# A change to a kernel

A Trainium2 kernel in raw Bass. Each change is traced through the code before it is run; then its result is given, and at the end why.

## The inputs

From the reference program:

~~~python
D_MODEL = 1024
BATCH = 1
SEQ = 256
DEPTH = 2
MEM_LEN = 256
GRID_W = 64
CHUNK = 128
Q_BLOCK = 128
EPS = 1e-6
GM_GROUPS = 4
GM_GROUP_DIM = 128
GM_WIDTH = GM_GROUPS * GM_GROUP_DIM
HEAD_DIM = 64
N_Q_HEADS = 8
N_KV_HEADS = 2
Q_PER_KV = N_Q_HEADS // N_KV_HEADS
ATT_WIDTH = N_Q_HEADS * HEAD_DIM
KV_WIDTH = N_KV_HEADS * HEAD_DIM
ROPE_THETA = 10000.0
MIX_WIDTH = GM_WIDTH + ATT_WIDTH
IN_WIDTH = 2 * GM_WIDTH + ATT_WIDTH + 2 * KV_WIDTH
SPLITS = (GM_WIDTH, 2 * GM_WIDTH, 2 * GM_WIDTH + ATT_WIDTH, 2 * GM_WIDTH + ATT_WIDTH + KV_WIDTH)
X_HEADS = 4
X_HEAD_DIM = D_MODEL // X_HEADS
N_EXPERTS = 16
EC_FACTOR = 2
EXPERT_FF = 1024
RWKV_HEADS = 8
RWKV_HEAD_DIM = 64
RWKV_DIM = RWKV_HEADS * RWKV_HEAD_DIM
DECAY_LORA = 64
ICLR_LORA = 64
GATE_LORA = 128
LNX_EPS = 64e-5
MLA_HEADS = 8
QK_NOPE_DIM = 64
QK_ROPE_DIM = 32
V_HEAD_DIM = 64
Q_LORA_RANK = 256
KV_LORA_RANK = 128
NEG_INF = -1e30
FFN_DIM = 2816
CONV_WIDTH = 3
NORM_EPS = 1e-6
MAX_POS_OFFSET = 1024
def setup_inputs(seed=0):
    out = dict(first_inputs(seed))
    for name, value in second_inputs(seed + 1).items():
        if name != "x":
            out[name + "_2"] = value
    return out
def setup_inputs(seed=0):
    import zlib
    import numpy as np
    out = dict(_drawn_inputs(seed))
    spreads = {}
    factors = {'xattn_norm_g': 4.088,
     'attn_norm_2': 2.767,
     'iclr_base_2': 2.971,
     'lnx_w_2': 6.483,
     'lnx_b_2': 6.608,
     'q_norm_2': 8.0,
     'kv_norm_2': 7.12,
     'conv_b_2': 3.676,
     'final_norm_2': 7.883,
     'ffn_norm_2': 2.969}
    for name, (base, spread) in spreads.items():
        noise = np.random.default_rng([zlib.crc32(name.encode()), seed]).standard_normal(out[name].shape)
        drawn = base * np.exp(spread * noise) if base else spread * noise
        out[name] = jnp.asarray(drawn.astype(out[name].dtype))
    for name, factor in factors.items():
        out[name] = (out[name] * factor).astype(out[name].dtype)
    return out
~~~

## The kernel

This version passes the check below. Parts that the changes do not touch are left out, as marked.

~~~python
import math
import numpy as np
import concourse.bass as bass
from concourse import mybir
from concourse.alu_op_type import AluOpType as ALU
F32 = mybir.dt.float32
F32R = mybir.dt.float32r
I32 = mybir.dt.int32
ACT = mybir.ActivationFunctionType
AX = mybir.AxisListType
P = 128
D = 1024
KD = D // P
T = 256
NT = T // P
L = 2
EPS = 1e-6
BANK = 512
GM_W, GM_G = 512, 4
NQ, NKV, HD = 8, 2, 64
HEADS_QK = NQ + NKV
XH, XD = 4, 256
E, CAP, FF = 16, 32, 1024
# ... lines 24 to 31 left out
MH = 8
# ... lines 33 to 35 left out
NF = FFN // P
# ... lines 37 to 56 left out
EXPERT_SLABS = [E - 2 if s < GATE_SLOTS else E - 1 if s == LAST_SLOT else E for s in range(SLOTS)]
# ... lines 58 to 63 left out
    [((4 + i) % SLOTS, 2) for i in range(NUP)] + [((4 + NUP + i) % SLOTS, 1) for i in range(NDN)])
H_OUT2, HALVES2 = 8, 12
W_IN2, W_LAT, W_GATES, W_ORW, W_OMLA, W_OUT2, W_UP, W_DN = 0, 4, 5, 9, 10, 11, 13, 13 + NUP
CONST_COLS = {}
# ... lines 68 to 74 stand in the diff
        CONST_COLS[name] = (at, width)
        at += width
    return at
NCONST = _const_layout()
def constants():
    c = np.zeros((P, NCONST), np.float32)
    def put(name, value):
        at, width = CONST_COLS[name]
        c[:, at:at + width] = np.asarray(value, np.float32).reshape(-1, width)
    i = np.arange(P)
    put("ident", np.eye(P))
    put("head_sum", i[:, None] // 64 == i[None, :] // 64)
    put("ones", np.ones((P, P)))
    n = HD // 4
    freqs = np.exp(-math.log(10000.0) * np.arange(n, dtype=np.float32) / n).astype(np.float32)
    t = np.arange(T)
    ang = np.concatenate([(t // 64).astype(np.float32)[:, None] * freqs, (t % 64).astype(np.float32)[:, None] * freqs], 1)
# ... lines 92 to 97 stand in the diff
    r, s = r % CH, np.arange(CH)[None, :]
    put("low16", (s < r) & (r // 16 == s // 16))
    put("up16", (r < s) & (r // 16 == s // 16))
    put("low32x", r // 16 == s // 16 + 1)
    put("up32", r < s)
    put("eye32", r == s)
    put("eye64", i[:, None] % HD == np.arange(HD)[None, :])
    put("scan", np.broadcast_to((t % CH != 0), (P, T)))
    put("freq", np.broadcast_to(np.power(np.float32(10000.0), -np.arange(0, PE_D, 2, dtype=np.float32) / PE_D), (P, PE_D // 2)))
    eps = np.full(64, EPS)
    eps[32:52] = 64 * EPS
    put("neg_half", np.full((P, 1), -0.5))
    put("kk_eps", np.full((P, 1), 1e-12))
    put("lnx_eps", np.full((P, 1), LNX_EPS))
    put("eps", np.broadcast_to(eps, (P, 64)))
    return c
def _layout(items):
    cols, at = {}, 0
# ... lines 116 to 119 left out
PAR1, SOON1 = _layout((("mix_g", 8), ("x_g", 8), ("ffn_g", 8), ("branch_g", 8), ("b_s", GM_G), ("router", KD * E)))
PAR2, SOON2 = _layout((("attn_g", 8), ("ffn_g", 8), ("mu", 14), ("decay_base", 4), ("iclr_base", 4), ("k_k", 4),
# ... lines 122 to 138 left out
def lay_out(a):
    soon1 = np.concatenate([
        columns(a["mix_norm_g"]), columns(a["xattn_norm_g"]), expert_rows(a["ffn_norm_g"]),
        columns(np.reshape(a["branch_norm_g"], (L, 2 * GM_W))), np.swapaxes(a["gm_b_s"], 1, 2),
        expert_rows(a["w_router"])], axis=2)
    late1 = np.concatenate([
        np.asarray(a["gm_w_s"]).transpose(0, 3, 1, 2).reshape(L, P, GM_G * P),
        rows(a["gm_v_norm_g"]), rows(a["q_norm_g"]), rows(a["k_norm_g"])], axis=2)
    soon2 = np.concatenate([
# ... lines 148 to 150 left out
        columns(np.reshape(a["conv_w_2"], (L, 3 * FFN))), columns(a["conv_b_2"])], axis=2)
    late2 = np.concatenate([
        np.concatenate([a["w_decay_up_2"], a["w_iclr_up_2"]], axis=1), np.asarray(a["w_gate_up_2"])], axis=2)
    soon = np.zeros((2 * L + 1, P, SOON), np.float32)
    soon[0:L, :, 0:SOON1], soon[L:2 * L, :, 0:SOON2] = soon1, soon2
    fix = np.concatenate([columns(a["mem_norm_g"]), columns(a["final_norm_g"]), rows(np.asarray(a["final_norm_g"])[None])[0],
                          rows(np.asarray(a["final_norm_2"])[None])[0]], axis=1)
# ... lines 158 to 162 left out
def group(name, pre=(), first=(), mid=(), second=(), post=()):
    GROUPS[name] = (pre, first, mid, second, post)
group("mem", pre=[("mem_loaded", 16 * NT)])
group("ident", pre=[("ident_loaded", 16)])
# ... lines 167 to 171 left out
    group(n, pre=[(n, c)])
# ... lines 173 to 184 left out
      first=[("h1_rstd", 1), ("k_rstd", 1), ("q_rstd", 1), ("v_rstd", 1), ("br_rstd", 1), ("h2_rstd", 1), ("h3_rstd", 1)],
# ... lines 186 to 188 left out
      first=[("h1_mean", 1), ("k_mean", 1), ("q_mean", 1), ("v_mean", 1), ("br_mean", 1), ("h2_mean", 1), ("h3_mean", 2)],
# ... lines 190 to 224 left out
group("mem_pe", first=[("xq_full", 4), ("xv0_full", 2), ("xs_full", 2), ("xv1_full", 2), ("xpT_full", 4), ("xo_full", 4)])
group("mem_act", first=[("xq_cols", 4), ("xv0_rows", 2), ("xs_exp", NT * XH), ("xv1_rows", 2), ("xpT_a", 2), ("xo_cols_a", 4)])
group("memk_pe", first=[("xk_full", 4)])
group("memk_act", first=[("xk_cols", 3)])
# ... lines 229 to 240 stand in the diff
group("rope_dve", pre=[("rope_ang", 1)])
group("rope_act", mid=[("rope_set", 2)])
for n, c in (("rw_full", 7), ("kk_full", 2), ("lat_full", 2), ("lora_full", 4), ("kk_root", 2), ("kk_sq", 1), ("kk_unit", 1), ("lat_rows", 2)):
    group(n, second=[(n, c)])
group("rw_act", second=[("rw_scaled", 14), ("lora_in", 1), ("lora_sig", 8), ("decays", 3)])
group("rw_dve", second=[("mu_set", 1), ("rw_cols", 14), ("log_w", 1), ("log_c", 4), ("c_less", 1)])
for n, c in (("pair_in", 4), ("tok_T", 8), ("tok_a", 8), ("prod_full", 7), ("prod_masked", 9), ("inv_full", 11), ("inv_a", 5),
# ... lines 248 to 251 left out
    group(n, second=[(n, c)])
# ... lines 253 to 282 left out
    def at(self, signal, l, k=None):
        sem, base, per, at, n = self.of[signal]
        k = n if k is None else k
        return sem, l * per + (base + at) + k
    def prev(self, signal, l):
        sem, base, per, at, n = self.of[signal]
# ... lines 289 to 293 left out
def allocate(nc, ctx):
# ... lines 295 to 301 left out
    m.xn = sb("xn", NT, D)
    hT_at = -(-nc.sbuf_base // 32) * 32
    m.hT = sb("hT", KD, T)
# ... lines 305 to 315 left out
    m.ps = ctx.enter_context(nc.psum_tensor("ps", [P, 8, BANK], F32))
# ... lines 317 to 319 left out
    m.at, m.prev = m.s.at, m.s.prev
    def const(name):
        at, width = CONST_COLS[name]
        return m.con[:, at:at + width]
    m.const = const
    m.ident = const("ident")
    def par(cols, name):
        at, width = cols[name]
        return m.par[:, at:at + width]
    m.par1 = lambda name: par(PAR1, name)
# ... lines 330 to 353 left out
    m.xqT, m.xv = view(KD, T, at=base), view(NT, D)
    m.xp, m.xpT = view(NT, XH, T), view(NT, XH, T)
    m.mem_rows = view(NT, D, at=16384)
    m.first_gate = view(GATE_SLOTS, 4, D, at=base)
# ... lines 358 to 363 stand in the diff
    m.onehot, m.gated = view(NT, CAP), view(NT, P)
    m.tokT, m.gu, m.sil, m.hid = view(KD, CAP), view(BANK), view(4, 64), view(4, 2, CAP)
    m.pick, m.dn = view(T), view(2, BANK)
    m.R, m.K, m.V = view(PAIRS, T, at=0), view(PAIRS, T), view(PAIRS, T)
# ... lines 368 to 372 left out
    flat = m.xn[:, :, :].rearrange("p t d -> p (t d)")
# ... lines 374 to 377 left out
    names = ("X", "D", "ID", "DT")
# ... lines 379 to 383 left out
    m.S = view(NCH - 2, PAIRS, HD, at=9536)
# ... lines 385 to 392 left out
    m.kmT = m.xn[:, :, :].rearrange("p t (h b) -> p (t h) b", b=T)
    m.pm = (view(MH, P, at=after_lat + 2 * PAIRS * T), m.hT[:, :, :])
    m.pmT = m.xn[:, :, :].rearrange("p t (h k b) -> p (t h) k b", k=2, b=P)
# ... lines 396 to 415 left out
    m.fin2 = m.hT[:, 0:4, :].rearrange("p k n -> p (k n)")
# ... lines 417 to 423 left out
def act_high_columns(m, act, dst, gain, full, base, done, banks=range(4)):
    for b in banks:
        act.wait_ge(full, base + b + 1)
        for k in (2 * b, 2 * b + 1):
            m.nc.scalar.activation(dst[:, k, :], m.ps[:, b, (k % 2) * T:(k % 2 + 1) * T], ACT.Copy,
                                   scale=gain[:, k:k + 1]).then_inc(done, 1)
# ... lines 430 to 437 left out
        ins = m.nc.tensor.matmul(out, lhs[a], rhs[b], start=start and i == 0, stop=stop and i == 2)
# ... lines 439 to 441 left out
def act_squares(m, act, src, junk, sums, scale, done):
    for s, j, c in zip(src, junk, sums):
        m.nc.scalar.activation(j, s, ACT.Square, scale=scale, accum_out=c).then_inc(done, 1)
def pe_columns(m, src, full, banks=range(4), cols=lambda k: slice(k * P, (k + 1) * P), freed=None):
    for b in banks:
        for k in range(2):
            for t in range(NT):
                ins = m.nc.tensor.transpose(m.ps[:, b, k * T + t * P:k * T + (t + 1) * P], src[:, t, cols(2 * b + k)], m.ident)
# ... lines 450 to 456 left out
def act_columns(m, act, dst, gain, full, base, done):
    for b in (0, 1):
        act.wait_ge(full, base + b + 1)
        for k in (2 * b, 2 * b + 1):
            m.nc.scalar.activation(dst[:, k, :], m.ps[:, b, (k % 2) * T:(k % 2 + 1) * T], ACT.Copy,
                                   scale=gain[:, k:k + 1]).then_inc(done, 1)
# ... lines 463 to 472 left out
    ins = None
# ... lines 474 to 479 left out
    ins = None
    for i, k in enumerate(ks):
        ins = m.nc.tensor.matmul(out, w[:, k, c:c + P], rhs[:, k, :], start=i == 0, stop=i == len(ks) - 1)
    return ins
def sync_start(m, sp):
    for s in range(SLOTS):
        sp.sem_inc(m.free[s], 1)
    sp.dma_start(m.ident, m.d["consts"][:, 0:P]).then_inc(m.s("ident_loaded"), 16)
# ... lines 488 to 504 left out
def gpsimd_rstd(m, pool, l, name, squares, c, width, eps):
    at = CONST_COLS["eps"][0] + eps
# ... lines 507 to 510 left out
    m.nc.gpsimd.tensor_tensor(out, out, m.const("neg_half").to_broadcast([P, width]), ALU.pow).then_inc(m.s(name + "_rstd"), 1)
def gpsimd_rstd_halves(m, pool, l, name, squares):
    eps = CONST_COLS["eps"][0]
    first, second, sums, out = m.stat[:, 0:2], m.stat[:, 2:4], m.stat[:, 66:68], m.stat[:, 64:66]
# ... lines 515 to 520 left out
    m.nc.gpsimd.tensor_tensor(out, sums, m.const("neg_half").to_broadcast([P, NT]), ALU.pow).then_inc(m.s(name + "_rstd"), 1)
# ... lines 522 to 574 left out
    def into_slots(first, names, e, held, parts=2):
# ... lines 576 to 617 left out
    first, i = ((W_IN1, q // 2) if q < H_OUT else (W_OUT1, q - H_OUT) if q < H_XQ else
                (W_XQ, (q - H_XQ) // 2) if q < H_XV else (W_XV, (q - H_XV) // 2) if q < H_XO else (W_XO, q - H_XO))
# ... lines 620 to 626 left out
    at = IN_HALF[q] * size if first == W_IN1 else buffer * size if first == W_XV else 0
# ... lines 628 to 633 left out
def tensor_first(m, pe, l):
    nc, ps, at = m.nc, m.ps, m.at
    mm = nc.tensor.matmul
# ... lines 637 to 645 left out
    def into_residual(first, q0, cols, half_cols, full, next_columns):
        for j in range(4):
            nh, kh = j // 2, j % 2
# ... lines 649 to 665 left out
    release = []
    def free_released(ins):
        ins.then_inc(used(release.pop()), 1)
# ... lines 669 to 683 left out
        for half in halves:
# ... lines 685 to 688 left out
    for half in range(2):
# ... lines 690 to 740 left out
    def probability_columns(t):
        pe.wait_ge(*at("sc_exp", l, NQ * (t + 1)))
        for b in range(4):
            for j in (2 * b, 2 * b + 1):
                for kt in range(2):
                    ins = nc.tensor.transpose(ps[:, score_bank(t) + b, (j % 2) * T + kt * P:(j % 2) * T + (kt + 1) * P],
                                              m.p[:, j, kt * P:(kt + 1) * P], m.ident)
            ins.then_inc(m.s("pT_full"), 1)
    def attended(t):
        pe.wait_ge(*at("pT_a", l, 2 * (t + 1)))
        pe.wait_ge(*at("pT_d", l, 2 * (t + 1)))
        for j in range(NQ):
            h = 4 * (j // 2 % 2) + 2 * (j % 2) + j // 4
            for kt in range(2):
                c = NQ * HD + NKV * HD + (h // 4) * HD
                ins = mm(ps[:, score_bank(t), h * HD:(h + 1) * HD], m.pT[:, j, kt, :], m.raw[:, kt, c:c + HD],
# ... lines 757 to 769 left out
    w_s = m.par1("w_s")
    for t in range(NT):
        for g in range(GM_G):
            ins = mm(ps[:, 5 + t, g * P:(g + 1) * P], w_s[:, g * P:(g + 1) * P], m.vg[:, t, g * P:(g + 1) * P],
# ... lines 774 to 782 left out
    pe_columns(m, m.xn, m.s("br_T"))
# ... lines 784 to 791 left out
    for j in range(2):
        for i in (2 * j, 2 * j + 1):
            w = parts(H_XQ + i, T)
            for c in range(2):
                for k in range(KD):
                    start, ins = exact(m, ps[:, 4 + i, c * T:(c + 1) * T], [a[:, k, c * P:(c + 1) * P] for a in w],
                                       [a[:, k, :] for a in columns], k == 0, k == KD - 1)
                    if release:
                        free_released(start)
            ins.then_inc(m.s("xq_full"), 1)
        release.append(W_XQ + j)
    def memory_values(j):
# ... lines 804 to 806 left out
        for half in range(2):
            w = parts(H_XV + 2 * j + half, BANK)
            for t in range(NT):
                for k in range(4):
# ... lines 811 to 813 left out
                    if release:
                        free_released(start)
# ... lines 816 to 819 left out
        release.append(W_XV + j)
    memory_values(0)
    pe.wait_ge(*at("xq_cols", l))
    for t in range(NT):
        for h in range(XH):
            for k in range(2):
                ins = mm(ps[:, 4 + 2 * t + h // 2, (h % 2) * T:(h % 2 + 1) * T], m.xqT[:, 2 * h + k, t * P:(t + 1) * P],
                         m.xkT[:, 2 * h + k, :], start=k == 0, stop=k == 1)
                if release:
                    free_released(ins)
# ... lines 830 to 832 left out
    for b in range(4):
        mt = b // 2
        for i in range(2):
            for t in range(NT):
                ins = nc.tensor.transpose(ps[:, 4 + b, i * T + t * P:i * T + (t + 1) * P],
                                          m.xp[:, t, 2 * (b % 2) + i, mt * P:(mt + 1) * P], m.ident)
# ... lines 839 to 842 left out
    for c in range(KD):
        h = c // 2
        for mt in range(2):
            ins = mm(ps[:, c // 2, (c % 2) * T:(c % 2 + 1) * T], m.xv[:, mt, c * P:(c + 1) * P], m.xpT[:, mt, h, :],
                     start=mt == 0, stop=mt == 1)
        if c % 2:
            ins.then_inc(m.s("xo_full"), 1)
    into_residual(W_XO, H_XO, "xo_cols_d", 2, "out2_full", lambda: next_columns("x_attended", "h3_T", (0,), expert_cols))
    tensor_experts(m, pe, l, release, free_released, next_columns)
# ... lines 852 to 878 stand in the diff
    ins.then_inc(s("top_T"), 1)
# ... lines 880 to 892 stand in the diff
        down = (w[4], m.second_down if second else w[5])
        gate_up = [m.first_gate[:, i] if own_gate and i < GATE_SLOTS else w[i] for i in range(4)]
        def slab_landed(s):
            if s == LAST_SLOT:
# ... lines 897 to 901 left out
                pe.wait_ge(m.landed[s], l * LANDED1_LAYER[s] + (LANDED1[s] + 16) + e * 16)
                if second and s == GATE_SLOTS:
                    pe.wait_ge(*at("second_up_rows_loaded", l))
            elif own_gate:
# ... lines 906 to 915 stand in the diff
                i = 2 * (g // 2) + k // 4
                if k % 4 == 0 and g % 2 == 0:
                    slab_landed(i)
                ins = mm(ps[32 * g:32 * g + CAP, 1, :], m.tokT[:, k, :],
# ... lines 920 to 925 stand in the diff
            gather(n + 1)
        pe.wait_ge(m.s("gu_rows"), n)
        for c in range(4):
            ins = nc.tensor.transpose(ps[:, 0, c * P:(c + 1) * P], m.gu[:, c::4], m.ident)
# ... lines 930 to 935 stand in the diff
            pe.wait_ge(s("tok_cols"), n + 1)
        for half in range(2):
            slab_landed(4 + half)
            for nh in range(2):
                for c in range(4):
                    ins = mm(ps[32 * c:32 * c + CAP, 2 + nh, :], m.hid[:, c, half, :],
                             down[half][:, c, nh * BANK:(nh + 1) * BANK], start=half == 0, stop=half == 1)
# ... lines 943 to 946 left out
        for nh in range(2):
            pe.wait_ge(m.s("dn_rows_a" if nh == 0 else "dn_rows_d"), n)
            for t in range(NT):
                ins = mm(ps[:, 4 + 2 * nh + t, :], m.pick[:, t * P:(t + 1) * P], m.dn[:, nh, :], start=False, stop=True,
                         skip_group_check=True)
                if nh == 0 and t == 0 and not second:
                    ins.then_inc(m.free[5], 1)
            if last:
# ... lines 955 to 960 stand in the diff
    with pe.Fori(3, E - 1) as e:
        expert(e)
    expert(E - 1, last=True)
def norm_squares(m, act, x_ready, done, junk=None):
    sem, count = x_ready
    for t in range(NT):
        act.wait_ge(sem, count - (NT - 1 - t))
        act_squares(m, act, [m.x[:, t, :]], [(m.xn if junk is None else junk)[:, t, :]], [m.stat[:, t:t + 1]], D ** -0.5, done)
def two(bank):
    return bank.rearrange("p (a b) -> p a b", b=T)
S_MAX, S_SUM, S_INV = 128, 144, 160
S_XMAX, S_XSUM, S_XINV = 176, 184, 192
S_RMAX, S_RSUM, S_RINV = 200, 202, 204
S_XSCALE = 224
S_BOTH = 226
def scalar_first(m, act, l):
    nc, ps, at, s = m.nc, m.ps, m.at, m.s
    go = nc.scalar.activation
    col = lambda c: m.stat[:, c:c + 1]
    def high_columns(dst, src, gain):
        return go(dst, src, ACT.Copy, scale=gain)
# ... lines 982 to 993 left out
    act_high_columns(m, act, m.hT_hi1, m.par1("mix_g"), *at("h1_T", l, 0), s("h1_cols_a"), (0, 1))
    split(1)
    act_high_columns(m, act, m.hT_hi1, m.par1("mix_g"), *at("h1_T", l, 0), s("h1_cols_a"), (2, 3))
    x_ready(m, act, l, 1)
    act_squares(m, act, [m.x[:, t, :] for t in range(NT)], [m.xn[:, t, :] for t in range(NT)], [col(t) for t in range(NT)],
# ... lines 999 to 1001 left out
    def squares(q0, n, t, b, done):
        act.wait_ge(*at("q_rows" if n == BANK else "k_rows", l, t + 1))
        go(m.qk_sq[:, t, q0:q0 + n], ps[:, b + t, 0:n], ACT.Square, scale=col(64 + t)).then_inc(s(done), 1)
    def gelu(dst, full, b, done):
        for t in range(NT):
            act.wait_ge(*at(full, l, t + 1))
            go(dst[:, t, :], ps[:, b + t, :], ACT.Gelu_apprx_tanh, scale=col(64 + t)).then_inc(s(done), 1)
# ... lines 1009 to 1027 left out
    act_squares(m, act, [m.vg[:, t, :] for t in range(NT)], [m.xn[:, t, 0:GM_W] for t in range(NT)],
                [col(4 + t) for t in range(NT)], GM_W ** -0.5, s("v_sq"))
    for t in range(NT):
# ... lines 1031 to 1033 left out
        for j in range(NQ):
            h = 4 * (j // 2 % 2) + 2 * (j % 2) + j // 4
            go(m.p[:, j, :], two(ps[:, score_bank(t) + j // 2, :])[:, j % 2, :], ACT.Exp, bias=col(S_MAX + NQ * t + j),
               scale=col(96 + NQ * t + h), accum_out=col(S_SUM + NQ * t + h)).then_inc(s("sc_exp"), 1)
# ... lines 1038 to 1043 left out
    def branch_squares(t, br):
        part = slice(br * GM_W, (br + 1) * GM_W)
        go(m.xn[:, t, part], m.merged[:, t, part], ACT.Square, scale=GM_W ** -0.5,
           accum_out=col(6 + 2 * t + br)).then_inc(s("br_sq"), 1)
# ... lines 1048 to 1055 left out
    act_high_columns(m, act, m.hT_hi1, m.par1("branch_g"), *at("br_T", l, 0), s("br_cols_a"), (0, 1))
    memory_keys(2)
    split(H_OUT + 1, "br_xn")
    act_high_columns(m, act, m.hT_hi1, m.par1("branch_g"), *at("br_T", l, 0), s("br_cols_a"), (2, 3))
    split(H_OUT + 2, "half_used", 4)
    split(H_OUT + 3, "out1_full", 2)
    act_high_columns(m, act, m.hT_hi1, m.par1("x_g"), *at("h2_T", l, 0), s("h2_cols_a"), (0, 1))
    split(H_XQ, "out1_full")
    act_high_columns(m, act, m.hT_hi1, m.par1("x_g"), *at("h2_T", l, 0), s("h2_cols_a"), (2, 3))
# ... lines 1065 to 1083 left out
    for t in range(NT):
        act.wait_ge(*at("xs_max", l, t + 1))
        for h in range(XH):
            go(m.xp[:, t, h, :], two(ps[:, 4 + 2 * t + h // 2, :])[:, h % 2, :], ACT.Exp, bias=col(S_XMAX + XH * t + h),
               scale=col(S_XSCALE + t), accum_out=col(S_XSUM + XH * t + h)).then_inc(s("xs_exp"), 1)
# ... lines 1089 to 1099 left out
    def expert_order(half):
        part = slice(half * BANK, (half + 1) * BANK)
        act.wait_ge(*at("h3_sq", l, 2 * half + 2))
        for t in range(NT):
            go(m.xn[:, t, part].rearrange("p (c i) -> p i c", c=4), m.x[:, t, part].rearrange("p (i c) -> p i c", c=4), ACT.Copy)\
# ... lines 1105 to 1107 left out
    for half in range(2):
# ... lines 1109 to 1112 left out
        act_squares(m, act, [m.x[:, t, part] for t in range(NT)], [m.xn[:, t, part] for t in range(NT)],
                    [col(2 * half + t) for t in range(NT)], D ** -0.5, s("h3_sq"))
        if half == 0:
            expert_order(half)
# ... lines 1117 to 1123 stand in the diff
    def expert(e):
        n = e + (l * E + 1)
        act.wait_ge(s("gu_full"), n)
        go(m.gu, ps[:, 1, :], ACT.Copy).then_inc(s("gu_rows"), 1)
        act.wait_ge(s("gu_T"), n)
        go(m.sil, gate, ACT.Silu).then_inc(s("gate_silu"), 1)
        act.wait_ge(s("dn_full"), 2 * n - 1)
        go(m.dn[:, 0, :], ps[:, 2, :], ACT.Copy).then_inc(s("dn_rows_a"), 1)
    with act.Fori(0, E - 1) as e:
        expert(e)
    expert(E - 1)
# ... lines 1135 to 1138 left out
    for nh in range(2):
        act.wait_ge(*at("acc_full", l, nh + 1))
        go(m.x[:, 0, nh * BANK:(nh + 1) * BANK], ps[:, 4 + 2 * nh, :], ACT.Copy).then_inc(s("x_routed_a"), 1)
# ... lines 1142 to 1144 left out
def expert_columns(m, eng, l, done, b, scaled):
    eng.wait_ge(*m.at("h3_T", l, b + 1))
    for k in (2 * b, 2 * b + 1):
        scaled(m.hT[:, k, :], m.ps[:, b, (k % 2) * T:(k % 2 + 1) * T], m.par1("ffn_g")[:, k:k + 1]).then_inc(m.s(done), 1)
def gpsimd_first(m, pool, l):
    at, s = m.at, m.s
# ... lines 1151 to 1167 left out
def add_into_x(m, dve, full, base, done, halves=(0, 1)):
    for i in range(2 * halves[0], 2 * halves[-1] + 2):
        nh, t = i // 2, i % 2
        dve.wait_ge(full, base + i + 1)
        xs = m.x[:, t, nh * BANK:(nh + 1) * BANK]
        m.nc.vector.tensor_tensor(xs, xs, m.ps[:, 4 + i, :], ALU.add).then_inc(done, 1)
def bc(ap, n):
    return ap.unsqueeze(len(ap.shape)).to_broadcast([*ap.shape, n])
# ... lines 1176 to 1180 left out
        for half in halves:
# ... lines 1182 to 1193 left out
def vector_mix(m, dve, l):
    v, ps, at, s = m.nc.vector, m.ps, m.at, m.s
# ... lines 1196 to 1199 left out
    low_columns("h1", m.par1("mix_g"), (0, 1))
# ... lines 1201 to 1203 left out
    q_g, k_g = (m.par1("qk_g")[:, g * HD:(g + 1) * HD].unsqueeze(1) for g in range(2))
    cos, sin = (m.const(n).rearrange("p (t i) -> p t i", t=NT) for n in ("cos1", "sin1"))
# ... lines 1206 to 1234 left out
    for t in range(NT):
        dve.wait_ge(*at("qkv_full", l, 2 + t + 1))
        scale = m.stat[:, 64 + t:65 + t]
# ... lines 1238 to 1245 left out
    v.tensor_reduce(ss_k, sq[:, :, NQ:], axis=AX.X, op=ALU.add).then_inc(s("k_ss"), 1)
# ... lines 1247 to 1249 left out
    v.tensor_reduce(ss_q, sq[:, :, 0:NQ], axis=AX.X, op=ALU.add).then_inc(s("q_ss"), 1)
# ... lines 1251 to 1260 left out
        ins = v.tensor_copy(m.kd[:, t], m.rot[:, t, NQ:, :].unsqueeze(2).to_broadcast([P, NKV, 2, HD]))
# ... lines 1262 to 1267 left out
    def maxima(t):
        dve.wait_ge(*at("sc_full", l, t + 1))
        mx = m.stat[:, S_MAX + NQ * t:S_MAX + NQ * (t + 1)]
        v.tensor_reduce(mx, ps[:, score_bank(t):score_bank(t) + 4, :].rearrange("p b (j n) -> p (b j) n", n=T), axis=AX.X,
# ... lines 1272 to 1276 left out
        four = mx.rearrange("p (a b c) -> p a b c", a=2, b=2)
# ... lines 1278 to 1285 left out
    def attended(t):
# ... lines 1287 to 1291 left out
        v.tensor_tensor(m.merged[:, t, GM_W:].rearrange("p (h d) -> p h d", d=HD),
                        ps[:, score_bank(t), :].rearrange("p (h d) -> p h d", d=HD), bc(inv, HD), ALU.mult)\
# ... lines 1294 to 1296 left out
    for t in range(NT):
        v.scalar_tensor_tensor(m.vg[:, t, :], m.vg[:, t, :], m.stat[:, 68 + t:69 + t], m.par1("v_g"), ALU.mult, ALU.mult)\
# ... lines 1299 to 1304 left out
    for t in range(NT):
        dve.wait_ge(*at("mix_full", l, t + 1))
        for g in range(GM_G):
            part = slice(g * P, (g + 1) * P)
            v.scalar_tensor_tensor(m.merged[:, t, part], ps[:, 5 + t, part], m.par1("b_s")[:, g:g + 1], m.ug[:, t, part],
# ... lines 1310 to 1313 left out
    for t in range(NT):
        for br in range(2):
            part = slice(br * GM_W, (br + 1) * GM_W)
            c = 70 + 2 * t + br
            v.tensor_scalar(m.xn[:, t, part], m.merged[:, t, part], m.stat[:, c:c + 1], None, ALU.mult).then_inc(s("br_xn"), 1)
    for half in range(2):
        split(H_OUT + half)
        dve_low_columns(m, dve, m.hT_lo, m.hT_hi1, m.par1("branch_g"), *at("br_cols_a", l, 0), s("br_cols_d"), (2 * half, 2 * half + 1))
# ... lines 1322 to 1324 left out
    low_columns("h2", m.par1("x_g"), (0,))
    add_into_x(m, dve, *at("out1_full", l, 0), s("x_mixed"), (1,))
def vector_memory(m, dve, l):
    v, ps, at, s = m.nc.vector, m.ps, m.at, m.s
    split, low_columns = vector_parts(m, dve, l)
    split(H_XQ)
    low_columns("h2", m.par1("x_g"), (1,))
# ... lines 1332 to 1340 left out
    for t in range(NT):
        dve.wait_ge(*at("xs_full", l, t + 1))
        mx = m.stat[:, S_XMAX + XH * t:S_XMAX + XH * (t + 1)]
        v.tensor_reduce(mx, ps[:, 4 + 2 * t:4 + 2 * t + 2, :].rearrange("p b (j n) -> p (b j) n", n=T), axis=AX.X, op=ALU.max)
        dve.drain()
        v.tensor_scalar(mx, mx, m.stat[:, S_XSCALE + t:S_XSCALE + t + 1], -1.0, ALU.mult, ALU.mult).then_inc(s("xs_max"), 1)
    for t in range(NT):
# ... lines 1348 to 1351 left out
        v.tensor_tensor(m.xp[:, t], m.xp[:, t], bc(inv, T), ALU.mult).then_inc(s("xp_rows"), 1)
# ... lines 1353 to 1368 left out
    add_into_x(m, dve, *at("out2_full", l, 0), s("x_attended"), (1,))
def dve_scaled(m):
    return lambda dst, src, gain: m.nc.vector.tensor_scalar(dst, src, gain, None, ALU.mult)
def vector_route(m, dve, l):
# ... lines 1373 to 1381 stand in the diff
    dve.wait_ge(*at("router_exp", l))
    inv = m.stat[:, S_RINV:S_RINV + NT]
    v.reciprocal(inv, m.stat[:, S_RSUM:S_RSUM + NT])
    dve.drain()
# ... lines 1386 to 1397 stand in the diff
    dve.drain()
    v.tensor_tensor_scan(slots, m.const("ones")[0:E, 0:1].to_broadcast([E, T]), m.mask[0:E], 0.0, ALU.mult, ALU.add)
    dve.drain()
    v.tensor_tensor(slots, slots, m.mask[0:E], ALU.mult).then_inc(s("top_found"), 1)
    dve.wait_ge(*at("top_T", l))
    v.tensor_copy(m.topc, ps[:, 1, 0:NT * E].rearrange("p (t e) -> p t e", e=E)).then_inc(s("topc_set"), 1)
    dve.wait_ge(*at("topc_set", l))
    expert_places(m, l, 0)
def expert_places(m, l, e):
    v, s = m.nc.vector, m.s
    for t in range(NT):
        ins = v.tensor_scalar(m.onehot[:, t, :], m.const("iota_slot")[:, 0:CAP], m.topc[:, t, bass.ds(e, 1)],
                              m.stat[:, 64 + t:65 + t], ALU.is_equal, ALU.mult)
    ins.then_inc(s("onehot"), 1)
    for t in range(NT):
        ins = v.tensor_scalar(m.gated[:, t, :], m.const("iota_slot"), m.topc[:, t, bass.ds(e, 1)], m.aff[:, t, bass.ds(e, 1)],
                              ALU.is_equal, ALU.mult)
    ins.then_inc(s("gated"), 1)
def vector_experts(m, dve, l):
    v, ps, at, s = m.nc.vector, m.ps, m.at, m.s
# ... lines 1418 to 1425 stand in the diff
        dve.wait_ge(s("pick_T"), n)
        v.tensor_copy(m.pick, ps[:, 3, 0:T]).then_inc(s("pick"), 1)
        if not last:
            expert_places(m, l, e + 1)
            token_columns(n + 1)
        else:
            dve.wait_ge(s("tok_cols"), n)
# ... lines 1433 to 1437 left out
        dve.wait_ge(s("gate_silu"), n)
        v.tensor_tensor(m.hid.rearrange("p c h n -> p c (h n)"), m.sil, up, ALU.mult).then_inc(s("hid_cols"), 1)
        dve.wait_ge(s("dn_full"), 2 * n)
        v.tensor_copy(m.dn[:, 1, :], ps[:, 3, :]).then_inc(s("dn_rows_d"), 1)
    with dve.Fori(0, E - 1) as e:
        expert(e)
    expert(E - 1, last=True)
    for nh in range(2):
        dve.wait_ge(*at("acc_full", l, nh + 1))
        v.tensor_copy(m.x[:, 1, nh * BANK:(nh + 1) * BANK], ps[:, 5 + 2 * nh, :]).then_inc(s("x_routed_d"), 1)
        if nh == 0 and l + 1 < L:
            dve.wait_ge(*at("w1_hi", l + 1, 1))
            low(m, *half1(m, 0)[1:]).then_inc(s("w1_lo"), 1)
        elif nh == 0:
# ... lines 1452 to 1459 left out
def scalar_between(m, act):
    x_ready(m, act, L, 1)
    act_squares(m, act, [m.x[:, t, :] for t in range(NT)], [m.xn[:, t, :] for t in range(NT)],
                [m.stat[:, 16 + t:17 + t] for t in range(NT)], D ** -0.5, m.s("f1_sq"))
def gpsimd_between(m, pool):
    pool.wait_ge(m.s("gu_full"), (L - 1) * E + 3)
# ... lines 1466 to 1520 left out
def tensor_second(m, pe, l):
    nc, ps, at, s = m.nc, m.ps, m.at, m.s
    mm = nc.tensor.matmul
    release = []
# ... lines 1525 to 1531 left out
    def free_released(ins):
        if release:
            ins.then_inc(used(release.pop()), 1)
# ... lines 1535 to 1545 left out
    for half in range(2):
# ... lines 1547 to 1603 left out
    for j, src in ((1, m.o2T), (0, m.yaT)):
# ... lines 1605 to 1607 left out
        for i in range(4):
            nh, t = i // 2, i % 2
# ... lines 1610 to 1616 left out
    for half in range(2):
# ... lines 1618 to 1620 left out
    for j in range(4):
        nh, kh = j // 2, j % 2
# ... lines 1623 to 1660 left out
    for r in range(NF // 2):
# ... lines 1662 to 1665 left out
        for b in order:
            nh, t = b // 2, b % 2
# ... lines 1668 to 1691 left out
        slot, half = PLAN2[W_OUT2 + (q - H_OUT2) // 2].slot, slice(q % 2 * (SLAB // 2), (q % 2 + 1) * (SLAB // 2))
        return m.hi[:, (q + l) % 2], m.ring_lo[:, slot, half], m.ring[:, slot, half]
    slot, half = PLAN2[W_IN2 + q // 2].slot, slice(q % 2 * T, (q % 2 + 1) * T)
# ... lines 1695 to 1698 left out
    half = slice(q % 2 * (SLAB // 2), (q % 2 + 1) * (SLAB // 2))
# ... lines 1700 to 1705 left out
    at = 0
# ... lines 1707 to 1725 left out
    slot, half = PLAN2[W_GATES + j].slot, slice(h * (SLAB // 2), (h + 1) * (SLAB // 2))
# ... lines 1727 to 1729 left out
def tensor_rwkv(m, pe, l, landed, used):
    nc, ps, at, s, M = m.nc, m.ps, m.at, m.s, m.mat
    mm = nc.tensor.matmul
    tiles = [(p, t) for p in range(PAIRS) for t in range(NT)]
    def wait(signal, k=None):
# ... lines 1735 to 1762 left out
    def turn(b, src, half):
# ... lines 1764 to 1767 left out
        ins.then_inc(s("tok_T"), 1)
# ... lines 1769 to 1798 left out
    for half in range(2):
# ... lines 1800 to 1806 left out
    for half in range(2):
# ... lines 1808 to 1835 left out
    for half in range(2):
# ... lines 1837 to 1855 left out
    for half in range(2):
# ... lines 1857 to 1921 left out
    for c in range(1, NCH):
        for g in range(2):
# ... lines 1924 to 1934 left out
            for p, r in halves:
                c0 = (p % 2) * T + c * CH
                ins = mm(ps[r, 4 + g, c0:c0 + CH], state(p, r), m.QT[r, p, c * CH:(c + 1) * CH], start=False, stop=True,
                         skip_group_check=True)
# ... lines 1939 to 1941 left out
def tensor_mla(m, pe, l, used, free_released):
    nc, ps, at, s = m.nc, m.ps, m.at, m.s
    mm = nc.tensor.matmul
    head_sum = m.const("head_sum")
    def head_sums(b0, src, signal):
        for b in range(2):
            mm(ps[:, b0 + b, :], head_sum, src[:, 2 * b:2 * b + 2, :], start=True, stop=True).then_inc(s(signal), 1)
# ... lines 1949 to 1960 left out
    for i in range(8):
# ... lines 1962 to 1971 left out
        else:
            c0 = (i % 2) * BANK
            mm(out, m.latT[:, 2, t * P:(t + 1) * P], kv_up[:, 0, c0:c0 + BANK], start=True, stop=True).then_inc(s("kv2_full"), 1)
# ... lines 1975 to 2053 left out
def scalar_second(m, act, l):
    nc, ps, at, s = m.nc, m.ps, m.at, m.s
    go = nc.scalar.activation
    col = lambda c: m.stat[:, c:c + 1]
# ... lines 2058 to 2087 left out
    for q, banks in SHIFT_ORDER:
        if q < H_OUT2:
            split_in(q)
        for b in banks:
            act.wait_ge(*at("rw_in", l, b + 1))
            for i in (2 * b, 2 * b + 1):
                go(shift_tile(m, i), half_bank(m, SHIFT_BANKS[b], i % 2), ACT.Copy, scale=col(S_MU + i)).then_inc(s("rw_scaled"), 1)
    def lat_rows(t):
        act.wait_ge(*at("lat_full", l, t + 1))
        go(m.lat[:, t, :], ps[:, 3 + t, 0:LAT], ACT.Copy, scale=factor_col(m, l, t)).then_inc(s("lat_rows"), 1)
    lat_rows(0)
    for b in range(2):
        act.wait_ge(*at("kk_full", l, b + 1))
        go(m.rs[:, 2 * b:2 * b + 2, :], two(ps[:, 6 + b, :]), ACT.Sqrt, bias=m.const("kk_eps")).then_inc(s("kk_root"), 1)
    act.wait_ge(*at("rw_cols", l, 13))
    go(m.wa[0:64, :], m.wa[0:64, :], ACT.Tanh).then_inc(s("lora_in"), 1)
    for b in range(4):
        act.wait_ge(*at("lora_full", l, b + 1))
        for i in range(2):
            tile = 2 * (b % 2) + i
            go((m.LW, m.A)[b // 2][:, tile, :], half_bank(m, LORA_BANKS[b], i), ACT.Sigmoid,
               bias=m.par2(("decay_base", "iclr_base")[b // 2])[:, tile:tile + 1]).then_inc(s("lora_sig"), 1)
# ... lines 2110 to 2113 left out
    go(m.LW, m.LW, ACT.Exp).then_inc(s("decays"), 1)
    go(m.E1, m.C, ACT.Exp).then_inc(s("decays"), 1)
    act.wait_ge(*at("decays", l, 2))
    go(m.C, m.C, ACT.Exp, scale=-1.0).then_inc(s("decays"), 1)
# ... lines 2118 to 2120 left out
    for t in range(NT):
        for i, part in enumerate((slice(0, QL), slice(QL, QL + KVL))):
            n = part.stop - part.start
            go(junk[:, t * (QL + KVL) + part.start:t * (QL + KVL) + part.stop], m.lat[:, t, part], ACT.Square,
               scale=n ** -0.5, accum_out=col(10 + 2 * t + i)).then_inc(s("l_sq"), 1)
    scalar_rwkv(m, act, l)
    for c in range(3):
# ... lines 2128 to 2130 left out
        go(m.latT[:, c, :], half_bank(m, 2 + c // 2, c % 2), ACT.Copy, scale=gain).then_inc(s("l_cols"), 1)
# ... lines 2132 to 2135 left out
    for b in range(2):
        act.wait_ge(*at("y_mid", l, b + 1))
        go(m.LW[:, 2 * b:2 * b + 2, :], m.y[:, 2 * b:2 * b + 2, :], ACT.Square, scale=HD ** -0.5).then_inc(s("gn_sq"), 1)
# ... lines 2139 to 2144 left out
        half = slice(4 * (i % 2), 4 * (i % 2) + 4)
# ... lines 2146 to 2154 left out
    for i, (t, h0, h1) in enumerate(mla_parts()):
# ... lines 2156 to 2159 left out
        for h in range(h0, h1):
            go(m.pm[t][:, h, 0:(t + 1) * P], mla_scores(m, t)[:, h, :], ACT.Exp, bias=col(S_MAX + MH * t + h), scale=QKD ** -0.5,
               accum_out=col(S_SUM + MH * t + h)).then_inc(s("s2_exp"), 1)
# ... lines 2163 to 2167 left out
    for b in range(2):
        go(m.C[:, 2 * b:2 * b + 2, :], m.C[:, 2 * b:2 * b + 2, :], ACT.Sqrt, bias=m.const("lnx_eps")).then_inc(s("gn_root"), 1)
# ... lines 2170 to 2191 left out
    for j in range(NUP):
# ... lines 2193 to 2198 left out
        for c in range(2):
            f = 2 * j + c
            go(m.cb[:, j % 2, c, :], half_bank(m, up_bank(j, 0), c), ACT.Identity, bias=m.par2("conv_b")[:, f:f + 1],
               scale=m.par2("conv_w")[:, 2 * NF + f:2 * NF + f + 1]).then_inc(s("up_base"), 1)
# ... lines 2203 to 2226 left out
def scalar_rwkv(m, act, l):
    ps, at, s, M = m.ps, m.at, m.s, m.mat
    go = m.nc.scalar.activation
    rows = [0]
    def wait(signal, k=None):
# ... lines 2232 to 2239 left out
    def tokens(k, dst):
        for half in range(2):
            wait("tok_T", k + half + 1)
# ... lines 2243 to 2274 left out
    for half in range(2):
        wait("tok_T", 7 + half)
# ... lines 2277 to 2290 left out
    at, s = m.at, m.s
# ... lines 2292 to 2333 left out
def vector_second(m, dve, l):
    v, ps, at, s = m.nc.vector, m.ps, m.at, m.s
# ... lines 2336 to 2354 left out
    v.tensor_tensor(m.hT[:, :, :], m.n1_hi[:, :, :], m.n1_lo[:, :, :], ALU.add).then_inc(s("n1_whole"), 1)
# ... lines 2356 to 2381 left out
    for i in range(PAIRS):
        v.tensor_tensor_scan(m.C[:, i, :], m.const("scan"), m.LW[:, i, :], 0.0, ALU.mult, ALU.add).then_inc(s("log_c"), 1)
# ... lines 2384 to 2400 left out
    for i in range(4):
        nh, t = i // 2, i % 2
# ... lines 2403 to 2406 left out
        v.tensor_tensor(m.xn[:, t, nh * BANK:(nh + 1) * BANK], m.m1[:, 0, :], m.m1[:, 1, :], ALU.add).then_inc(s("merged"), 1)
# ... lines 2408 to 2428 left out
    for j in range(NUP):
# ... lines 2430 to 2450 left out
        gated = m.cb[:, j % 2]
# ... lines 2452 to 2463 left out
    for i, b in enumerate(DOWN_ORDER[l]):
        nh, t = b // 2, b % 2
# ... lines 2466 to 2478 left out
    bank = two(m.ps[:, b, :])
    return m.nc.vector.tensor_tensor(bank, bank, m.factors[:, :].unsqueeze(1).to_broadcast([P, 2, T]), ALU.mult)
def vector_rwkv(m, dve, l):
    v, ps, at, s, M = m.nc.vector, m.ps, m.at, m.s, m.mat
    tt, stt = v.tensor_tensor, v.scalar_tensor_tensor
    def wait(signal, k=None):
# ... lines 2485 to 2559 left out
        ins = tt(chunk(m.G, c), inner(c), m.const("eye64").unsqueeze(1).to_broadcast(tall), ALU.add)
# ... lines 2561 to 2568 left out
        ins = tt(chunk(m.H, c), inner(c), ends[:, :, c].unsqueeze(2).to_broadcast(tall), ALU.mult)
# ... lines 2570 to 2582 left out
    v, ps, at, s = m.nc.vector, m.ps, m.at, m.s
# ... lines 2584 to 2598 left out
def vector_mla(m, dve, l):
    v, ps, at, s = m.nc.vector, m.ps, m.at, m.s
# ... lines 2601 to 2629 left out
    def maximum(i):
        t, h0, h1 = mla_parts()[i]
        dve.wait_ge(*at("s2_full", l, i + 1))
        mx = m.stat[:, S_MAX + MH * t + h0:S_MAX + MH * t + h1]
        v.tensor_reduce(mx, mla_scores(m, t)[:, h0:h1, :], axis=AX.X, op=ALU.max)
        dve.drain()
        v.tensor_scalar(mx, mx, -QKD ** -0.5, None, ALU.mult).then_inc(s("s2_max"), 1)
    def normalise(i):
# ... lines 2638 to 2643 left out
        tt(rows, rows, bc(inv, (t + 1) * P), ALU.mult).then_inc(s("p2_rows"), 1)
# ... lines 2645 to 2665 left out
def gpsimd_end(m, pool):
    pool.wait_ge(*m.at("up_act", L - 1))
    pool.dma_start(m.fin2, m.d["fix"][:, 2 * KD + D:2 * KD + 2 * D]).then_inc(m.s("fin2_loaded"), 16)
    at = CONST_COLS["eps"][0]
    for t in range(NT):
# ... lines 2671 to 2674 left out
        m.nc.gpsimd.tensor_tensor(out, out, m.const("neg_half"), ALU.pow).then_inc(m.s("f2_rstd"), 1)
# ... lines 2676 to 2681 left out
def sync_end(m, sp, out):
    for t in range(NT):
        sp.wait_ge(*m.at("y_final", 0, t + 1))
        sp.dma_start(out[0, t * P:(t + 1) * P, :], m.xn[:, t, :]).then_inc(m.s("out_stored"), 16)
# ... lines 2686 to 2743 left out
~~~

## The check

Each version is built for the chip and then run in the instruction-level simulator with its race detector on. The run must end, and the outputs must be finite and agree with the reference within bounds. A version can fail by a data race, a semaphore race, a deadlock, NaN or inf, wrong values, a read of memory that it has not written, or a refusal by the build. The simulator fills memory that was never written with NaN and refuses most reads of bytes that still belong to an earlier tile.

## Change 1, to the kernel above

~~~diff
--- before.py
+++ after.py
@@ -68,7 +68,7 @@
 def _const_layout():
     at = 0
     for name, width in (("ident", P), ("head_sum", P), ("ones", P), ("cos1", NT * HD // 2), ("sin1", NT * HD // 2),
-                        ("iota_slot", P), ("causal", P),
+                        ("iota_slot", P), ("causal", P), ("expert_sum", E),
                         ("up32d", P), ("low16", CH), ("up16", CH), ("low32x", CH), ("up32", CH), ("eye32", CH), ("eye64", HD),
                         ("scan", T), ("freq", PE_D // 2), ("eps", 64), ("neg_half", 1), ("kk_eps", 1),
                         ("lnx_eps", 1)):
@@ -92,6 +92,9 @@
     put("cos1", np.cos(ang).reshape(NT, P, HD // 2).transpose(1, 0, 2).reshape(P, -1))
     put("sin1", np.sin(ang).reshape(NT, P, HD // 2).transpose(1, 0, 2).reshape(P, -1))
     put("iota_slot", np.broadcast_to(i % CAP + 1, (P, P)))
+    even = np.arange(E) == i[:, None] % CAP
+    odd = np.arange(E) == i[:, None] % CAP - E
+    put("expert_sum", np.where((i[:, None] // CAP) % 2 == 0, even, odd))
     put("causal", np.where(i[None, :] <= i[:, None], 0.0, -1e30))
     r, s = i[:, None], i[None, :]
     put("up32d", (r <= s) & (r // CH == s // CH))
@@ -229,12 +232,12 @@
 group("memk_dve", first=[("xk0_cols", 1)])
 group("mem_scale", first=[("xs_scale", 1)])
 group("mem_dve", first=[("xs_max", 2), ("xp_rows", 2), ("xpT_d", 2), ("xo_cols_d", 4)])
-group("route_pe", first=[("router_full", 2), ("aff_T", 1), ("top_T", 1)])
+group("route_pe", first=[("router_parts", 1), ("router_full", 1), ("aff_T", 1), ("top_T", 1)])
 group("route_act", first=[("router_exp", 2)])
 group("x_perm", first=[("x_perm", 4)])
-group("route_dve", first=[("router_max", 1), ("aff_rows", 1), ("top_found", 1), ("topc_set", 1)])
+group("route_dve", first=[("router_rows", 1), ("router_max", 1), ("aff_rows", 1), ("top_found", 1), ("topc_set", 1)])
 group("acc_full", first=[("acc_full", 2)])
-for n in ("onehot", "gated", "tok_full", "pick_T", "gu_full", "gu_T", "tok_cols", "hid_cols", "pick", "gu_rows", "gate_silu",
+for n in ("onehot", "gated", "tok_full", "tok_rows", "tok_T", "pick_T", "gu_full", "gu_T", "tok_cols", "hid_cols", "pick", "gu_rows", "gate_silu",
           "dn_rows_a", "dn_rows_d"):
     group(n, first=[(n, E)])
 group("dn_full", first=[("dn_full", 2 * E)])
@@ -358,6 +361,7 @@
     m.second_down = view(4, D, at=10240)
     m.aff = view(NT, E, at=14336)
     m.work = view(2, T)
+    m.router_rows, m.tok_rows = m.work[:, 0, :], m.work[:, 1, :]
     m.mask, m.slots = view(T), view(T)
     m.best = view(8)
     m.topc = view(NT, E)
@@ -852,27 +856,34 @@
 def tensor_experts(m, pe, l, release, free_released, next_columns):
     nc, ps, at, s = m.nc, m.ps, m.at, m.s
     mm = nc.tensor.matmul
-    router = m.par1("router").rearrange("p (k e) -> p k e", e=E)
+    router = m.par1("router")
+    def into_sums(nh, t):
+        mm(ps[:, 4 + 2 * nh + t, :], m.ident, m.x[:, t, nh * BANK:(nh + 1) * BANK], start=True, stop=False, skip_group_check=True)
     for half in range(2):
         if half == 1:
             next_columns("x_attended", "h3_T", (1,), expert_cols)
         pe.wait_ge(*at("h3_cols_a", l, 2 * half + 2))
         pe.wait_ge(*at("h3_cols_d", l, 2 * half + 2))
-        for t in range(NT):
-            for k in range(4 * half, 4 * half + 4):
-                ins = mm(ps[:, 4 + t, 0:E], m.hT[:, k, t * P:(t + 1) * P], router[:, k, :], start=k == 0, stop=k == KD - 1)
-                if release:
-                    free_released(ins)
-            if half == 1:
-                ins.then_inc(s("router_full"), 1)
+        for g in range(4):
+            k = 4 * half + g
+            ins = mm(ps[CAP * g:CAP * g + CAP, 4, 0:T], router[:, (k - g % 2) * E:(k - g % 2) * E + CAP], m.hT[:, k, :],
+                     start=half == 0, stop=half == 1)
+            if release:
+                free_released(ins)
+        if half == 1:
+            ins.then_inc(s("router_parts"), 1)
+    into_sums(1, 0)
+    pe.wait_ge(*at("router_rows", l))
+    for t in range(NT):
+        ins = mm(ps[:, 5, t * E:(t + 1) * E], m.router_rows[:, t * P:(t + 1) * P], m.const("expert_sum"), start=True, stop=True)
+    ins.then_inc(s("router_full"), 1)
+    into_sums(1, 1)
     pe.wait_ge(*at("aff_rows", l))
     for t in range(NT):
         ins = nc.tensor.transpose(ps[0:E, 0, t * P:(t + 1) * P], m.aff[:, t, :], m.ident)
     ins.then_inc(s("aff_T"), 1)
-    for nh in range(2):
-        for t in range(NT):
-            mm(ps[:, 4 + 2 * nh + t, :], m.ident, m.x[:, t, nh * BANK:(nh + 1) * BANK], start=True, stop=False,
-               skip_group_check=True)
+    for t in range(NT):
+        into_sums(0, t)
     pe.wait_ge(*at("top_found", l))
     for t in range(NT):
         ins = nc.tensor.transpose(ps[:, 1, t * E:(t + 1) * E], m.slots[0:E, t * P:(t + 1) * P], m.ident[0:E, 0:E])
@@ -880,13 +891,23 @@
     w = [slab(m, s, 4, D) for s in range(SLOTS)]
     def gather(n, behind_up=True):
         pe.wait_ge(s("onehot"), n)
-        for k in range(KD):
-            for t in range(NT):
-                ins = mm(ps[:, 2, k * CAP:(k + 1) * CAP], m.xn[:, t, k * P:(k + 1) * P], m.onehot[:, t, :],
+        for t in range(NT):
+            for g in range(4):
+                ins = mm(ps[CAP * g:CAP * g + CAP, 2, 0:T], m.onehot[:, t, :], m.xn[:, t, g * T:(g + 1) * T],
                          start=t == 0, stop=t == NT - 1)
-                if behind_up and k == 0 and t == 0:
+                if behind_up and g == 0 and t == 0:
                     ins.then_inc(m.free[3], 1)
         ins.then_inc(s("tok_full"), 1)
+    def turn_tokens(n):
+        pe.wait_ge(s("tok_rows"), n)
+        for c in range(2):
+            ins = nc.tensor.transpose(ps[:, 2, T + c * P:T + (c + 1) * P], m.tok_rows[:, c * P:(c + 1) * P], m.ident)
+        ins.then_inc(s("tok_T"), 1)
+    def turn_places(n):
+        pe.wait_ge(s("gated"), n)
+        for t in range(NT):
+            ins = nc.tensor.transpose(ps[:, 3, t * P:(t + 1) * P], m.gated[:, t, :], m.ident)
+        ins.then_inc(s("pick_T"), 1)
     def expert(e, first=False, second=False, third=False, last=False):
         n = e + (l * E + 1)
         own_gate = first or third
@@ -906,10 +927,8 @@
                 pe.wait_ge(*at("first_gate_loaded" if first else "third_gate_loaded", l))
             else:
                 pe.wait_ge(m.landed[s], l * LANDED1_LAYER[s] + LANDED1[s] - (0 if second else 16) + e * 16)
-        pe.wait_ge(s("gated"), n)
-        for t in range(NT):
-            ins = nc.tensor.transpose(ps[:, 3, t * P:(t + 1) * P], m.gated[:, t, :], m.ident)
-        ins.then_inc(s("pick_T"), 1)
+        if not first:
+            turn_places(n)
         pe.wait_ge(s("tok_cols"), n)
         for k in range(KD):
             for g in range(4):
@@ -920,6 +939,7 @@
                          gate_up[i][:, k % 4, (g % 2) * BANK:(g % 2 + 1) * BANK], start=k == 0, stop=k == KD - 1)
                 if first and k == 1 and g == 3:
                     ins.then_inc(s("first_rows_used"), 1)
+                    turn_places(n)
                 if k % 4 == 3 and g % 2 == 1 and (i >= GATE_SLOTS or not own_gate):
                     ins.then_inc(m.free[i] if i < 3 else m.s("gu_full"), 1)
         if not last:
@@ -930,6 +950,8 @@
             if last and c == 0:
                 ins.then_inc(m.free[3], 1)
         ins.then_inc(m.s("gu_T"), 1)
+        if not last:
+            turn_tokens(n + 1)
         pe.wait_ge(m.s("hid_cols"), n)
         pe.wait_ge(m.s("pick"), n)
         if not last:
@@ -955,6 +977,7 @@
                 ins.then_inc(s("acc_full"), 1)
     pe.wait_ge(*at("x_perm", l))
     gather(l * E + 1, behind_up=False)
+    turn_tokens(l * E + 1)
     expert(0, first=True)
     expert(1, second=True)
     expert(2, third=True)
@@ -1117,7 +1140,7 @@
     expert_columns(m, act, l, "h3_cols_a", 2, high_columns)
     act.wait_ge(*at("router_max", l))
     for t in range(NT):
-        go(m.aff[:, t, :], ps[:, 4 + t, 0:E], ACT.Exp, bias=col(S_RMAX + t), scale=col(64 + t), accum_out=col(S_RSUM + t))\
+        go(m.aff[:, t, :], ps[:, 5, t * E:(t + 1) * E], ACT.Exp, bias=col(S_RMAX + t), scale=col(64 + t), accum_out=col(S_RSUM + t))\
             .then_inc(s("router_exp"), 1)
     expert_order(1)
     gate = ps[:, 0, :].rearrange("p (c n) -> p c n", n=P)[:, :, 0:2 * CAP]
@@ -1373,9 +1396,11 @@
     v, ps, at, s = m.nc.vector, m.ps, m.at, m.s
     expert_columns(m, dve, l, "h3_cols_d", 3, dve_scaled(m))
     rstd = m.stat[:, 64:66]
+    dve.wait_ge(*at("router_parts", l))
+    v.tensor_copy(m.router_rows, ps[:, 4, 0:T]).then_inc(s("router_rows"), 1)
     dve.wait_ge(*at("router_full", l))
     mx = m.stat[:, S_RMAX:S_RMAX + NT]
-    v.tensor_reduce(mx, ps[:, 4:6, 0:E], axis=AX.X, op=ALU.max)
+    v.tensor_reduce(mx, ps[:, 5, 0:NT * E].rearrange("p (t e) -> p t e", e=E), axis=AX.X, op=ALU.max)
     dve.drain()
     dve.wait_ge(*at("h3_rstd", l))
     v.scalar_tensor_tensor(mx, mx, -1.0, rstd, ALU.mult, ALU.mult).then_inc(s("router_max"), 1)
@@ -1386,12 +1411,11 @@
     v.tensor_tensor(m.aff, m.aff, bc(inv, E), ALU.mult).then_inc(s("aff_rows"), 1)
     dve.wait_ge(*at("aff_T", l))
     work, slots, best = m.work[0:E], m.slots[0:E], m.best[0:E]
-    v.tensor_copy(work[:, 0, :], ps[0:E, 0, 0:T])
-    dve.drain()
     for r in range(CAP // 8):
-        v.max(best, work[:, r % 2, :])
+        left = work[:, r % 2, :] if r else ps[0:E, 0, 0:T]
+        v.max(best, left)
         dve.drain()
-        v.match_replace(work[:, 1 - r % 2, :], best, work[:, r % 2, :], -1.0)
+        v.match_replace(work[:, 1 - r % 2, :], best, left, -1.0)
         dve.drain()
     left = work[:, CAP // 8 % 2, :]
     v.tensor_scalar(m.mask[0:E], left, 0.0, None, ALU.is_lt)
@@ -1418,8 +1442,10 @@
     up = ps[:, 0, :].rearrange("p (c n) -> p c n", n=P)[:, :, 2 * CAP:]
     def token_columns(n):
         dve.wait_ge(s("tok_full"), n)
-        v.tensor_tensor(m.tokT, ps[:, 2, 0:KD * CAP].rearrange("p (k c) -> p k c", c=CAP), bc(m.par1("ffn_g"), CAP), ALU.mult)\
-            .then_inc(s("tok_cols"), 1)
+        v.tensor_copy(m.tok_rows, ps[:, 2, 0:T]).then_inc(s("tok_rows"), 1)
+        dve.wait_ge(s("tok_T"), n)
+        v.tensor_tensor(m.tokT.rearrange("p (g c) n -> p c g n", c=2), ps[:, 2, T:].rearrange("p (c g n) -> p c g n", c=2, n=CAP),
+                        bc(m.par1("ffn_g").rearrange("p (g c) -> p c g", c=2), CAP), ALU.mult).then_inc(s("tok_cols"), 1)
     token_columns(l * E + 1)
     def expert(e, last=False):
         n = e + (l * E + 1)
~~~

### Trace

1. The hunks, in the diff's order.
   - `_const_layout` and `constants` gain `expert_sum`, `E` = 16 columns.
   - The group table splits off `router_parts` and `router_rows`. `router_full` falls from 2 to 1. `tok_rows` and `tok_T` join the per-expert list, E = 16 per first layer.
   - `m.router_rows` and `m.tok_rows` name the two halves of `m.work`.
   - `tensor_experts`: router partial sums in bank 4, their sum in bank 5, and residual seeds (`into_sums`) issued earlier.
   - `gather` writes four row groups in bank 2. `turn_tokens` and `turn_places` are new. The first expert's place transposes move into its gate loop.
   - ACT's router `Exp` reads bank 5.
   - DVE copies the router parts, reduces bank 5, and starts top-k directly from PSUM.
   - DVE's `token_columns` copies, waits for `tok_T`, then scales into `tokT`.

2. Router values. For k = 0, g = 0 the stationary columns are 0:32, so k's experts are rows 0..15. For k = 1, g = 1 they are again 0:32, with k's experts in rows 16..31. For k = 7, g = 3 they are 96:128, in range. `even` picks rows with i % 32 = e, `odd` those with i % 32 - 16 = e. The four groups lie in four quadrants of bank 4, and the Trainium skill's PSUM page gives each bank and quadrant its own zero region, so `start=half == 0` in one quadrant does not clear another. The values are right.

3. Banks 4 to 7. Does the early `into_sums(1, 0)` overwrite bank 6 before the residual add reads it? Half 1 is preceded by `next_columns("x_attended", "h3_T", (1,), expert_cols)` and the `h3_cols` waits, and those columns come from x after the adds. Bank 5 takes two `start=True` products in disjoint columns; the second clears bits, not data, and nothing accumulates there. `into_sums(0, t)` follows `aff_rows`, which follows `router_exp`, the last read of bank 5, and bank 4 was released by `router_rows`. These accesses are ordered.

4. `m.work`. DVE writes `router_rows` on all partitions after `router_parts`; PE reads it before `router_full`. Top-k with four rounds writes work[1], work[0], work[1], work[0]; its first write to work[0] follows DVE's wait for `router_full`. `second_down` spans 10240 to 14336 elements and `aff` starts at 14336, so neither overlaps `work`. The final `left` is work[0], as the index `CAP // 8 % 2` = 0 says. Reading `ps[0:E, 0, 0:T]` twice on DVE is one PSUM input per instruction, which is legal, and the next PE write of bank 0 comes much later, behind `gu_rows`.

5. Token layout. `gather` gives row 32g + n, column j the value for feature g·256 + j. The transpose puts it at partition p, column T + c·128 + 32g + n, with j = c·128 + p. The feature block is then k = 2g + c, and `"p (g c) n -> p c g n"` addresses exactly that; `ffn_g` is viewed the same way. All three operands are [128, 2, 4, 32]. `start=t == 0` is per quadrant. Layout closes.

6. Expert hand-off, n = 1, a middle n, and last. PE: gate/up, `gather(n+1)`, `gu_T`, `turn_tokens(n+1)`, then the wait on `hid_cols` n. DVE: `pick`, places n+1, `tok_full` n+1, copy and increment `tok_rows`, wait `tok_T` n+1, `tok_cols`, and only then `gate_silu` n. ACT raises `gate_silu` from `gu_T`, already issued before `turn_tokens`. No cycle. The down products overwrite bank 2 after `tok_cols` n+1. The last expert skips both `gather` and `turn_tokens`. Expert 0's `turn_places` runs once, after k = 1, g = 3; it writes bank 3 while bank 1 accumulates, and DVE raised `gated` before `token_columns`. `tok_rows` n+1 is overwritten only after DVE passed the preceding `tok_T`. Order inside the first phase holds.

7. New names. `router_parts`, `router_rows` and `tok_rows` have no other printed `group(...)` call. Is `tok_T` new? The later, unchanged table for the second block reads `for n, c in (("pair_in", 4), ("tok_T", 8), ("tok_a", 8), ...` and ends `group(n, second=[(n, c)])`. So the name is already in use.

8. Effect of the clash. `GROUPS[name] = (pre, first, mid, second, post)` assigns, it does not merge. The new call stores `first=[("tok_T", 16)]`; the later call replaces it with `second=[("tok_T", 8)]` and an empty `first`. No duplicate remains in the dictionary for a later pass to see. The counts built from it therefore hold eight per second layer and nothing for the first layers. The body that turns groups into `of` is left out, but `at` returns `l * per + (base + at) + k`, so only registered increments can enter the base.

9. Values at run time. `turn_tokens` increments the semaphore of `tok_T` once per expert: n = 1 to 16 in layer 0, and 17 to 32 in layer 1. The raw waits `dve.wait_ge(s("tok_T"), n)` match those, so the first phase runs correctly. The second block begins with the semaphore at 32. Its waits are `wait("tok_T", k + half + 1)` and `wait("tok_T", 7 + half)`: with base 0 they ask for 1 to 8 in layer 0 and 9 to 16 in layer 1. Every one is already satisfied.

10. Who is unprotected? In `tensor_rwkv`, `turn` transposes into a PSUM bank and ends `ins.then_inc(s("tok_T"), 1)`. In `scalar_rwkv`, `tokens(k, dst)` waits on this signal before evacuating. With the wait met in advance, nothing printed orders ACT's PSUM read behind PE's transpose of the same bank. The PSUM page adds that a PE write and an ACT read of one bank and quadrant together are a collision. Could other waits restore the order? Some lines of `tokens` are left out, but its printed wait is the one that names the transposes. Increments come from PE alone and the earlier 32 are complete, so the wait is not first of all a contested semaphore; the accesses are.

11. Forecast. The layout, banks and first-phase waits hold. The certain fault is the reused `tok_T`: its first-phase group is overwritten, and the second block's waits pass at once. The first thing met is an unordered PE write and ACT read of PSUM in the RWKV block. Wrong or NaN token values would follow behind it, and a semaphore report is a lesser possibility.

Verdict before the run: it fails with a data race (chance of passing: 4 in 100).

### Result

The version failed with a data race.

~~~text
PsumBankConflict: PSUM bank conflict (core 0): Activation READ(ps) and the earlier PE WRITE(ps) both use PSUM bank 4, partitions 0-31, and nothing orders them: the earlier instruction is PE instruction #4564 and engine Activation is only synchronized with PE instructions through #4560.
Prior Instruction I-7525 :  PE Matmult out=[dt.float32@ps_set+2432:[[4096, 128], [1, 128]]] in=[dt.float32@con_set:[[1475, 128], [1, 128]], dt.float32@area_set+2432:[[18752, 128], [1, 128]]] start_tensor_calc=True stop_tensor_calc=True is_transpose=True tile_size=(128, 128) tile_position=(0, 0)  update:S[tok_T]++1
Current Instruction I-1272 : ACT Activation wait:S[tok_T]>=1 out=[dt.float32@area_set+11584:[[18752, 128], [1, 512]]] in=[dt.float32@ps_set+2048:[[4096, 128], [1, 512]], 0, 1, 0] func=ActivationFunctionType.Copy  update:S[tok_a]++1
~~~

## Trying a fix

Steps 7 to 10 found it: ACT's `wait:S[tok_T]>=1` is met by first-phase increments, so its bank 4 read is ordered only through PE #4560, not transpose #4564. A repair must give `turn_tokens` its own signal; no other reused name is printed.

~~~diff
--- before.py
+++ after.py
@@ -238,5 +238,5 @@
 group("route_dve", first=[("router_rows", 1), ("router_max", 1), ("aff_rows", 1), ("top_found", 1), ("topc_set", 1)])
 group("acc_full", first=[("acc_full", 2)])
-for n in ("onehot", "gated", "tok_full", "tok_rows", "tok_T", "pick_T", "gu_full", "gu_T", "tok_cols", "hid_cols", "pick", "gu_rows", "gate_silu",
+for n in ("onehot", "gated", "tok_full", "tok_rows", "tok_turned", "pick_T", "gu_full", "gu_T", "tok_cols", "hid_cols", "pick", "gu_rows", "gate_silu",
           "dn_rows_a", "dn_rows_d"):
     group(n, first=[(n, E)])
@@ -903,5 +903,5 @@
         for c in range(2):
             ins = nc.tensor.transpose(ps[:, 2, T + c * P:T + (c + 1) * P], m.tok_rows[:, c * P:(c + 1) * P], m.ident)
-        ins.then_inc(s("tok_T"), 1)
+        ins.then_inc(s("tok_turned"), 1)
     def turn_places(n):
         pe.wait_ge(s("gated"), n)
@@ -1444,5 +1444,5 @@
         dve.wait_ge(s("tok_full"), n)
         v.tensor_copy(m.tok_rows, ps[:, 2, 0:T]).then_inc(s("tok_rows"), 1)
-        dve.wait_ge(s("tok_T"), n)
+        dve.wait_ge(s("tok_turned"), n)
         v.tensor_tensor(m.tokT.rearrange("p (g c) n -> p c g n", c=2), ps[:, 2, T:].rearrange("p (c g n) -> p c g n", c=2, n=CAP),
                         bc(m.par1("ffn_g").rearrange("p (g c) -> p c g", c=2), CAP), ALU.mult).then_inc(s("tok_cols"), 1)
~~~

With `tok_turned` counting 1 to 32 in the first block, `tok_T` starts the second block at 0 and its waits again follow PE's transposes. The message lies past the expert phase, which ran without a report. The new risks are one more semaphore, if the left-out allocation gives each group its own and stands near a limit, and a later fault hidden until now, such as wrong values. Neither looks likely. Chance of passing: 88 in 100.

The patched version passed the check.

The run confirms that, with `tok_turned` as a separate signal, both blocks pass the race detector and the values agree; the patched version was not run on a chip. The patch cures the fault and gives up no overlap and no part of the change. The forecast's worry about a semaphore limit rested on left-out allocation lines, and the build met none. The three hunks were tested only together.

## Why change 1 failed

The deciding rule is in the code: a signal's waits count from its registered increments, and `GROUPS[name] = (...)` keeps only the last registration of a name. Before the change PE raised `tok_T` only in the second block, so its waits began from zero and each ACT read followed the transposes it named.

A chip could meet the fault too (not run): the Trainium skill's PSUM page says a TensorE write and a ScalarE access to one bank and quadrant at once raise `PSUM_COLLISION` and return wrong data, and even without overlap ACT may read tiles not yet written.

The trace in hindsight. Step 7 decided it by looking for each new name elsewhere and finding the second `tok_T`; steps 8 to 10 carried it to the unordered PE write and ACT read, and their counts hold when recounted.

The printed `>=1` settles step 8's doubt about the omitted code that builds `of`: no first-phase share entered the base. Step 10 rested partly on omitted lines of `tokens`; the message shows no other wait restored the order. The patched version, which differs only by the rename, supports the layout, bank and hand-off findings of steps 2 to 6 in the simulator.

To carry over. When a change adds a signal to a table that assigns entries by name, search the whole table for that name. A later entry can silently replace the new count while the extra increments still reach the shared semaphore.
